# A change to a kernel

A Trainium2 kernel in raw Bass. Each change is traced through the code before it is run; then its result is given, and at the end why.

## The inputs

From the reference program:

~~~python
D_MODEL = 1024
BATCH = 1
SEQ = 512
DEPTH = 1
MEM_LEN = 256
HEAD_DIM = 64
ATTN_WIDTH = D_MODEL // 2
N_Q_HEADS = ATTN_WIDTH // HEAD_DIM
N_KV_HEADS = N_Q_HEADS // 4
Q_PER_KV = N_Q_HEADS // N_KV_HEADS
WINDOW = 128
BLOCK = 128
CONV_CH = D_MODEL // 4
CONV_WIDTH = 31
MEM_WIDTH = D_MODEL // 4
N_MEM_HEADS = MEM_WIDTH // HEAD_DIM
MIX_WIDTH = ATTN_WIDTH + CONV_CH + MEM_WIDTH
ROPE_THETA = 500000.0
ROPE_DIM = HEAD_DIM // 4
D_FF = 256 * math.ceil(8 * D_MODEL / 3 / 256)
EPS = 1e-6
Q_COLS = N_Q_HEADS * HEAD_DIM
KV_COLS = N_KV_HEADS * HEAD_DIM
GLU_COLS = 2 * CONV_CH
MQ_COLS = N_MEM_HEADS * HEAD_DIM
IN_COLS = Q_COLS + 2 * KV_COLS + GLU_COLS + MQ_COLS
SPLITS = [Q_COLS, Q_COLS + KV_COLS, Q_COLS + 2 * KV_COLS, Q_COLS + 2 * KV_COLS + GLU_COLS]
DEPTH_2 = 2
N_MIXERS = 2
N_HEADS = 16
N_KV_HEADS_2 = 4
GROUP = N_HEADS // N_KV_HEADS_2
IDX_HEADS = 8
IDX_DIM = 64
TOPK_MAX = 256
Q_BLOCK = 128
ROPE_THETA_2 = 10000.0
CONV_WIDTH_2 = 3
NORM_EPS = 1e-6
def setup_inputs(seed=0):
    out = dict(first_inputs(seed))
    for name, value in second_inputs(seed + 1).items():
        if name != "x":
            out[name + "_2"] = value
    return out
def setup_inputs(seed=0):
    import zlib
    import numpy as np
    out = dict(_drawn_inputs(seed))
    spreads = {}
    factors = {'g_q': 7.972,
     'g_k': 7.877,
     'sinks': 64.0,
     'b_dw': 3.859,
     'g_conv_ln': 2.918,
     'b_conv_ln': 8.0,
     'g_mem': 8.0,
     'g_mq': 8.0,
     'g_mk': 8.0,
     'norm1_g_2': 4.602,
     'norm2_g_2': 7.299,
     'attn_q_norm_g_2': 8.0,
     'attn_k_norm_g_2': 8.0,
     'idx_k_ln_g_2': 8.0,
     'idx_k_ln_b_2': 8.0}
    for name, (base, spread) in spreads.items():
        noise = np.random.default_rng([zlib.crc32(name.encode()), seed]).standard_normal(out[name].shape)
        drawn = base * np.exp(spread * noise) if base else spread * noise
        out[name] = __import__('jax').numpy.asarray(drawn.astype(out[name].dtype))
    for name, factor in factors.items():
        out[name] = (out[name] * factor).astype(out[name].dtype)
    return out
~~~

## The kernel

This version passes the check below. Parts that the changes do not touch are left out, as marked.

~~~python
from contextlib import ExitStack
import math
import numpy as np
import concourse.bass as bass
from concourse import mybir
ALU = mybir.AluOpType
ACT = mybir.ActivationFunctionType
F32 = mybir.dt.float32
F32R = mybir.dt.float32r
BF16 = mybir.dt.bfloat16
I32 = mybir.dt.int32
AX_X = mybir.AxisListType.X
P = 128
# ... lines 14 to 79 left out
    def at(self, key):
        assert self.keys[self.given] == key, (key, self.keys[self.given])
        self.given += 1
        return self.sem
def build(nc, A, out):
    ctx = ExitStack()
    with ctx:
# ... lines 87 to 102 left out
        ps = ctx.enter_context(nc.psum_tensor("ps", [P, 8 * T], F32))
# ... lines 104 to 116 left out
        (matsB, _, qB, kB, vB, qi, ki, _, dmask, score, relu, pB, pTB, qnB, hsB, hrB, ropB, kraw,
         ident16B, mask16B, qscB, qnsB, osbB) = \
            stage_memory([
                ("matsB", NMATS, F32), ("roomB", 2 * P, F32), ("qB", 8 * T, F32), ("kB", 2 * T, F32), ("vB", TT * 4 * HD, F32),
                ("qi", 4 * T, F32), ("ki", T, F32), ("roomB2", 2 * T, F32), ("dmask", 9 * P, BF16),
                ("score", 9 * P, F32), ("relu", 2 * T, F32), ("pB", 4 * T, F32),
                ("pTB", 4 * T, F32), ("qnB", 2 * T, F32), ("hsB", 2 * T, F32), ("hrB", T, F32), ("ropB", 2 * T, F32),
# ... lines 124 to 158 left out
        tab_one, tab_two, tab_sin, tab_cos = (ada_raw[:, n * T:(n + 1) * T] for n in range(4))
        def bank(n):
            return ps[:, n * T:(n + 1) * T]
        def chunk(t, k, width=T):
            return t[:, k * width:(k + 1) * width]
# ... lines 164 to 171 left out
        PAIRS_A = [("win", j, b) for j in range(4) for b in range(TT)] + [("mem", j, b) for j in range(2) for b in range(TT)]
        PAIRS_B = [("dsa", j, b) for b in range(TT) for j in range(8)]
        TILES_A = ["g0", "a0", "kA", "g1", "a1", "vA", "qA0", "qA1", "qA2", "qA3", "mq0", "mq1",
                   "mk0", "mk1", "mv0", "mv1"]
        TILES_B = ["ki", "wi", "qi0", "qi1", "qi2", "qi3", "vB0", "vB1", "kB0", "kB1"] + [f"qB{t}" for t in range(8)]
        first_job, at = {}, 0
# ... lines 178 to 263 left out
        def has_norm(t):
            return t[:2] in ("kA", "qA", "mq", "mk", "kB", "qB", "ki")
        def has_rope(t):
            return t[:2] in ("kA", "qA", "kB", "qB", "ki", "qi")
        def is_token_major(t):
            return t[:2] in ("vA", "mv", "vB", "wi")
        def is_query(t):
            return t[:2] in ("qA", "mq", "qB")
# ... lines 272 to 274 left out
        SCALED = [t for t in HEADS if is_query(t) or t[:2] == "qi"]
        def step_of_rope(t):
            if t == "ki":
                return 6
            at = (TILES_A if t in TILES_A else TILES_B).index(t)
# ... lines 280 to 283 left out
        ROPES = [t for tiles in (TILES_A, TILES_B) for m in range(len(tiles) + 4) for t in ropes_at(tiles, m)]
# ... lines 285 to 287 left out
        h_scaled = Marks(sem("h_scaled"), SCALED)
# ... lines 289 to 295 left out
        h_sin = Marks(sem("h_sin"), ROPES)
        h_roped = Marks(sem("h_roped"), ROPES)
        def ring_of(t):
            mine = [u for u in RINGED if (u in TILES_A) == (t in TILES_A)]
            return mine, mine.index(t)
# ... lines 301 to 303 left out
        def straight(t):
            if t in RINGED:
                return chunk(qnA if t in TILES_A else qnB, ring_of(t)[1] % 2)
            return {"kA": pA[:, 0:T], "ki": kraw[:, :], "kB0": chunk(pB, 2), "kB1": chunk(pB, 3)}[t]
        def turned(t):
            if t == "qB7":
                return relu[:, 0:T]
            if t in RINGED:
                return chunk(pTA if t in TILES_A else pTB, ring_of(t)[1] % 2)
            return {"kA": pA[:, T:2 * T], "ki": chunk(pTB, 2), "kB0": chunk(pTB, 2), "kB1": chunk(pTB, 3)}[t]
        def rot_sem(t):
            if t in RINGED:
                n = ring_of(t)[1]
                return rot_ring[n % 2 + (0 if t in TILES_A else 2)], 64 * (n // 2 + 1)
            return rot_key[t], 64
        def norm_columns(t, which):
            n = [u for u in NORMS if (u in TILES_A) == (t in TILES_A)].index(t)
            hr, count = (hrA if t in TILES_A else hrB), (2 * MT if t[:2] == "mk" else 2 * TT)
            return hr[:, which * 64 + n * 8:which * 64 + n * 8 + count]
        evac = Marks(sem("evac"), [t for t in TILES_A + TILES_B if is_token_major(t) or t == "ki" or t[0] == "g"])
        TURNED = [t for t in TILES_A + TILES_B if is_token_major(t)]
        v_turned = Marks(sem("v_turned"), TURNED)
        v_done = Marks(sem("v_done"), TURNED)
        def tile_bank(t):
            if t in TILES_B:
                return bank(TILES_B.index(t) % 4)
            m = TILES_A.index(t)
            return bank({0: 0, 1: 1, 2: 3, 3: 5}.get(m, (m + 1) % 2))
        def turn_bank(t):
            return bank(6) if t in TILES_A else tile_bank(t)
        def features_of(t):
            if t == "vA":
                return sig[:, :]
            if t[:2] == "mv":
                return sig[:, int(t[2]) * M:(int(t[2]) + 1) * M]
            return relu[0:8, 0:T] if t == "wi" else chunk(pB, int(t[2]))
        glu_done = Marks(sem("glu_done"), ["a0", "a1"])
        QUERIES = [t for t in TILES_A if is_query(t)], [t for t in TILES_B if is_query(t)]
        PAIRS = PAIRS_A + PAIRS_B
        HALVES = [pair + (half,) for pair in PAIRS for half in range(2)]
        GROUPS = [("a", n) for n in range(len(PAIRS_A) // 2)] + [("b", n) for n in range(len(PAIRS_B) // 2)]
        def keys_of(pair):
            return {"win": P if pair[2] == 0 else 2 * P, "mem": M, "dsa": (pair[2] + 1) * P}[pair[0]]
        def masked_by_dve(pair):
            return pair[0] == "dsa" and pair[2] == 3
        def group_of(pair):
            return GROUPS[PAIRS.index(pair) // 2]
        def first_pair(group):
            return PAIRS[2 * GROUPS.index(group)]
        def group_places(low, group):
            kind, j, b = first_pair(group)
            at = (GROUPS.index(group) % 2) * 2 * P
            scaled = (osbB if kind == "dsa" else osbA)[:, at:at + 2 * P]
            if kind == "dsa":
                return ((h_lo if low else h_hi)[:, j * T:(j + 2) * T].rearrange("p (k t) -> p k t", k=2)
                        [:, :, b * P:(b + 1) * P], scaled.rearrange("p (k t) -> p k t", k=2))
            return (oA_lo if low else oA_hi)[j if kind == "win" else 6 + j][:, b * P:(b + 2) * P], scaled
        def scores_of(pair, n):
            s = 2 * (PAIRS.index(pair) % 2)
            return ps[:, s * T:(s + 2) * T].rearrange("p (h k) -> p h k", h=2)[:, :, 0:n]
        def small2(what, pair):
            at = 4 * what + 2 * (PAIRS.index(pair) % 2)
            return small[:, at:at + 2]
        def small4(what, group):
            at = 16 + 16 * what + 4 * (GROUPS.index(group) % 4)
            return small[:, at:at + 4]
        def groups_at(at, pairs):
            last = len(pairs) - 4
            here = [at] if 0 <= at <= last and at % 2 == 0 else []
            return [group_of(pairs[n]) for n in here + ([last + 2] if at == last else [])]
        def summed(group):
            return bank(6 + GROUPS.index(group) % 2)[:, 0:2 * P]
        def spread_places(group):
            G = GROUPS.index(group)
            return bank(6 + G % 2)[:, 2 * P:4 * P], ada_raw[:, (G % 2) * T:(G % 2) * T + 2 * P]
        u_score = Marks(sem("u_score"), PAIRS)
        u_masked = Marks(sem("u_masked"), [p for p in PAIRS if masked_by_dve(p)])
        u_max = Marks(sem("u_max"), PAIRS)
        u_scaled = Marks(sem("u_scaled"), [p for p in PAIRS if p[0] == "win"])
        u_negmax = Marks(sem("u_negmax"), PAIRS)
        u_exp = Marks(sem("u_exp"), HALVES)
        u_turned = Marks(sem("u_turned"), PAIRS)
        u_pt_act = Marks(sem("u_pt_act"), PAIRS)
        SINKS = [g for g in GROUPS if first_pair(g)[0] == "win"]
        s_shift = Marks(sem("s_shift"), [p for p in PAIRS if p[0] == "win"])
        s_exp = Marks(sem("s_exp"), SINKS)
        s_sum = Marks(sem("s_sum"), SINKS)
        o_out = Marks(sem("o_out"), GROUPS)
        o_inv = Marks(sem("o_inv"), GROUPS)
        o_norm = Marks(sem("o_norm"), GROUPS)
        o_spread = Marks(sem("o_spread"), GROUPS)
        o_kept = Marks(sem("o_kept"), GROUPS)
        def low_by_pool(group):
            return group[0] == "b" and first_pair(group)[2] < TT - 1
        g_low = Marks(sem("g_low"), [g for g in GROUPS if low_by_pool(g)])
        G_ORDER = GROUPS[:len(PAIRS_A) // 2] + ["c0", "c1"] + GROUPS[len(PAIRS_A) // 2:]
        g_hi = Marks(sem("g_hi"), G_ORDER)
        g_lo = Marks(sem("g_lo"), [g for g in G_ORDER if not (g in GROUPS and low_by_pool(g))])
        IDX = [(b, h) for b in range(1, TT) for h in range(8)]
        i_score = Marks(sem("i_score"), IDX)
        i_relu = Marks(sem("i_relu"), IDX)
        i_sum = Marks(sem("i_sum"), IDX)
        TOPS = []
        for b in range(1, TT):
            TOPS += [(b, "tri")] + [(b, r, s) for r in range(ROUNDS) for s in ("max", "take")] + [(b, "mask")]
        top = Marks(sem("top"), TOPS)
# ... lines 410 to 412 left out
        TOP_EARLY = sum(before + between for before, between in TOPS_AT.values())
# ... lines 414 to 424 left out
        d_misc = Marks(sem("d_misc"),
                       ["geff0", "g0_scaled", "a0_scaled", "ident16A", "mask16A", "mem_rstd"] +
                       [("mem", k) for k in range(KC)] +
# ... lines 428 to 442 left out
        def query_column(pair):
            kind, j, b = pair
            return (j + 4 if kind == "mem" else j) * 2 * TT + b * 2
        def turned_and_kept(pair, pT, width):
            n, at = keys_of(pair), 2 * (PAIRS.index(pair) % 2) * width
            if pair[0] == "dsa":
# ... lines 449 to 452 left out
        def after(eng, marks, key):
            eng.wait_ge(marks.sem, marks.value[key])
        def after_nth(eng, marks, n):
            if n >= 0:
                eng.wait_ge(marks.sem, n + 1)
# ... lines 458 to 484 left out
        def unit_bank(u, what):
            at = (4 if u % 2 == 0 else 0) + "aebc".index(what)
# ... lines 487 to 516 left out
        def _(sp):
# ... lines 518 to 554 left out
            def swap_halves(t):
                if t in TILES_A:
                    sp.wait_ge(swaps_cleared, 1)
                if t in RINGED:
                    after(sp, h_scaled, t)
                    if before_in_ring(t):
                        after(sp, h_sin, before_in_ring(t))
                    if t == "qB7":
                        after(sp, i_sum, IDX[-1])
                else:
                    after(sp, h_normed, t)
                    if t == "kB0":
                        after(sp, h_sin, "ki")
                half = 8 if t in TILES_A else HD // 2
                for head in range(0, P, HD):
                    for to, of in ((head, head + half), (head + half, head)):
                        sp.dma_start(turned(t)[to:to + half, :], straight(t)[of:of + half, :]).then_inc(rot_sem(t)[0], 16)
            def mixer(tiles, mix, last, weights):
                J = first_job[mix]
                for j in range(len(tiles) + KC):
# ... lines 575 to 581 left out
                    due = [t for t in tiles if has_rope(t) and j == tiles.index(t) + {"q": 7, "k": 10 if t == "ki" else 9}[t[0]]]
# ... lines 583 to 597 left out
        def _(pool):
# ... lines 599 to 634 left out
            def tables(which, positions, freq, turn):
                pool.wait_ge(hid_done, (turn - 1) * FC + 12)
                if turn == 2:
                    after(pool, h_roped, "qA3")
# ... lines 639 to 643 left out
                def stands(step):
                    after(pool, g_misc, (which, step))
                    pool.wait_ge(hid_done, (turn - 1) * FC + 10 + (["pos"] + TAB).index(step))
# ... lines 647 to 650 left out
                pool.tensor_scalar(tab_two, tab_one, 1.0 / TWO_PI, ROUNDER, ALU.mult, ALU.add).then_inc(did("turns"), 1)
                stands("turns")
                pool.tensor_scalar(tab_two, tab_two, ROUNDER, None, ALU.subtract).then_inc(did("whole"), 1)
                for part, step, before in ((PI_A, "r1", "whole"), (PI_B, "r2", "r1"), (PI_C, "r3", "r2")):
                    stands(before)
                    pool.tensor_scalar(tab_sin, tab_two, part, None, ALU.mult).then_inc(did(step + "p"), 1)
                    stands(step + "p")
                    pool.tensor_tensor(tab_one, tab_one, tab_sin, ALU.subtract).then_inc(did(step), 1)
# ... lines 659 to 667 left out
            pool.dma_start(memx[:, :], A["mem"]).then_inc(stage_in, 16)
            pool.dma_start(matsA[:, :], A["mats"]).then_inc(stage_in, 16)
            def halve_memory(part, done, before):
                after(pool, g_misc, before)
                pool.tensor_tensor(qA[:, 0:part * M], qA[:, 0:part * M], qA[:, part * M:2 * part * M], ALU.add)\
# ... lines 673 to 694 left out
            after(pool, h_roped, "qA3")
# ... lines 696 to 701 left out
            for j in range(LEAD, len(TILES_B) + KC):
                if j == len(TILES_B) + LEAD:
                    turned_lows()
                if j == 9:
                    after(pool, h_roped, "qi3")
# ... lines 707 to 710 left out
                if 15 <= j <= 20:
                    after(pool, h_roped, f"qB{j - 15}")
                split(first_job["mixB"] + j)
            after(pool, h_roped, "qB7")
# ... lines 715 to 719 left out
        def _(pe):
# ... lines 721 to 779 left out
            def ffn(n):
# ... lines 781 to 816 left out
                def unit(i, e):
                    u = UNIT0[n] + e
                    m, F, g = nth_unit(n, u), n * FC + u, unit_job(n, u)
                    a, b, c = (unit_bank(u, what) for what in "abc")
# ... lines 821 to 888 left out
            def freed(tiles, m):
# ... lines 890 to 898 left out
                elif is_query(t) or t[:2] == "qi":
                    after(pe, h_scaled, t)
                else:
                    after(pe, h_gained, t)
            def tile_job(tiles, stage, m, n_norm, between):
# ... lines 904 to 908 left out
                mem = t[:2] in ("mk", "mv")
                if mem:
                    pe.wait_ge(mem_low, 1)
                for k in range(KC):
                    if ready:
                        ready(k)
                    if mem:
# ... lines 916 to 936 left out
            def head_sum(t, mats):
# ... lines 938 to 940 left out
                if t in TURNED_SQUARES:
# ... lines 942 to 945 left out
                    else:
                        after(pe, sq_kept, TURNED_SQUARES[TURNED_SQUARES.index(t) - 1])
# ... lines 948 to 952 left out
                if is_query(t):
# ... lines 954 to 957 left out
                    q = QUERIES[t[1] == "B"].index(t)
# ... lines 959 to 962 left out
                                       start=True, stop=True)
                    mm.then_inc(sq_read.at(t), 1)
                    return
                if h_std.value[t] > 1:
                    after(pe, h_std, h_std.keys[h_std.value[t] - 2])
                at = 64 + 8 * (h_std.value[t] - 1)
                for b in range(MT if t[:2] == "mk" else TT):
                    mm = pe.matmul(bank(4)[:, at + 2 * b:at + 2 * b + 2],
                                   hs[:, (n % 2) * T + b * P:(n % 2) * T + (b + 1) * P], mats[:, P:2 * P:HD],
                                   start=True, stop=True)
                mm.then_inc(sq_read.at(t), 1)
            def head_spread(t):
                after(pe, h_rstd, t)
                if t == "kA":
                    after(pe, evac, "g1")
                if t == "mk0":
                    after(pe, d_misc, ("mem", KC - 1))
                elif h_normed.value[t] > 1:
                    after(pe, h_normed, h_normed.keys[h_normed.value[t] - 2])
                rstd = norm_columns(t, 1)
                for b in range(MT if t[:2] == "mk" else TT):
                    for half in range(2):
                        mm = pe.matmul(bank(5)[half * HD:(half + 1) * HD, b * P:(b + 1) * P],
                                       rstd[:, 2 * b + half:2 * b + half + 1].to_broadcast([P, HD]), identity[:, :],
                                       start=True, stop=True)
                mm.then_inc(h_spread.at(t), 1)
            def attention(pairs, score, turn, values, sums, std, beside_exp):
                for u in range(len(pairs) + 5):
                    if u == 2:
                        after(pe, a_misc, std)
                        after(pe, u_score, pairs[1])
                        idle(beside_exp)
                    if u < len(pairs):
                        score(pairs[u])
                    if 2 <= u < len(pairs) + 2:
                        turn(pairs[u - 2])
                    if 3 <= u < len(pairs) + 3:
                        values(pairs[u - 3])
                        if u % 2 == 0:
                            group_spread(group_of(pairs[u - 3]))
                    sums(u)
            def pair_score(pair, q_of, k_of, ident, mask):
                X, n = PAIRS.index(pair), keys_of(pair)
                if X >= 2 and PAIRS[X - 2][0] in ("dsa", "win", "mem"):
                    after(pe, u_exp, PAIRS[X - 2] + (1,))
                to = scores_of(pair, n)
                for half in range(2):
                    rows = slice(half * HD, (half + 1) * HD)
                    mm = pe.matmul(to[:, half, :], q_of(rows), k_of(rows), start=True, stop=mask is None)
                if mask is not None:
                    for half in range(2):
                        mm = pe.matmul(to[:, half, :], ident, mask, start=False, stop=True)
                mm.then_inc(u_score.at(pair), 1)
            def turned_places(pair):
                n = keys_of(pair)
                if pair[0] == "dsa":
                    return [bank(4 + half)[:, 0:n] for half in range(2)]
                at = bank(4)
                return [at[:, half * n:(half + 1) * n] for half in range(2)]
            def pair_turn(pair, p, width, mats):
                X, n = PAIRS.index(pair), keys_of(pair)
                if X >= 1:
                    kept_before(PAIRS[X - 1])
                for half, to in enumerate(turned_places(pair)):
                    after(pe, u_exp, pair + (half,))
                    at = (2 * (X % 2) + half) * width
                    for c in range(n // P):
                        mm = pe.transpose(to[:, c * P:(c + 1) * P], p[:, at + c * P:at + (c + 1) * P], mats[:, 0:P])
                mm.then_inc(u_turned.at(pair), 1)
            def kept_before(pair):
                after(pe, u_pt_act, pair)
            def pair_values(pair, pT, width, values_of):
                X, n = PAIRS.index(pair), keys_of(pair)
                group = group_of(pair)
                G = GROUPS.index(group)
                kept_before(pair)
                if X % 2 == 0 and G >= 2:
                    after(pe, o_norm, GROUPS[G - 2])
                vs, second = [values_of(half) for half in range(2)], X % 2
                for c in range(len(vs[0])):
                    for half in range(2):
                        at = (2 * second + half) * width + c * P
                        mm = pe.matmul(summed(group)[half * HD:(half + 1) * HD, second * P:(second + 1) * P], vs[half][c],
                                       pT[:, at:at + P], start=c == 0, stop=c == len(vs[0]) - 1)
                if second:
                    mm.then_inc(o_out.at(group), 1)
            def group_spread(group):
                mats = matsA if group[0] == "a" else matsB
# ... lines 1051 to 1108 left out
            def scoreA(pair):
                kind, j, b = pair
                if PAIRS_A.index(pair) == 1:
                    after(pe, d_conv, (LEAVES_BANK[1], 1))
                if b == 0 and kind == "win":
                    after(pe, h_roped, f"qA{j}")
                if b == 0 and kind == "mem":
                    after(pe, h_normed, f"mk{j}")
                    after(pe, h_scaled, f"mq{j}")
                    after(pe, v_done, f"mv{j}")
                if kind == "win":
# ... lines 1120 to 1125 left out
            def valuesA(pair):
                kind, j, b = pair
                if kind == "win":
# ... lines 1129 to 1143 left out
            def index_pair(pair):
                I = IDX.index(pair[0])
                if I == 0:
                    after(pe, h_roped, "ki")
                if pair[0][0] == 1:
                    after(pe, h_roped, f"qi{pair[0][1] // 2}")
                after_nth(pe, i_relu, I - 1)
# ... lines 1151 to 1177 left out
            def scoreB(pair):
                _, j, b = pair
                n = (b + 1) * P
                if b == 0:
                    after(pe, h_roped, f"qB{j}")
# ... lines 1183 to 1185 left out
                pair_score(pair, lambda rows: qB[rows, j * T + b * P:j * T + (b + 1) * P],
# ... lines 1187 to 1198 left out
            after(pe, h_scaled, "qB7")
# ... lines 1200 to 1218 left out
        def _(act):
# ... lines 1220 to 1260 left out
            def tables(which, sign):
                after(act, g_misc, (which, "clamp"))
                act.activation(tab_sin, tab_one, ACT.Sin, scale=sign).then_inc(a_misc.at((which, "sin")), 1)
                act.activation(tab_two, tab_one, ACT.Abs).then_inc(a_misc.at((which, "abs")), 1)
                after(act, a_misc, (which, "abs"))
                act.activation(tab_cos, tab_two, ACT.Sin, bias=tiny[:, 1:2], scale=-1.0)\
# ... lines 1267 to 1437 left out
            def head_square(t, hs, src=None):
                n = h_sq.value[t] - 1
                W = M if t[:2] == "mk" else T
                after_nth(act, sq_read, n - 2)
# ... lines 1442 to 1445 left out
            def keep_squares(t):
                after(act, sq_read, t)
                turned_, first = bank(6 if t[1] == "B" else 7), QUERIES[t[1] == "B"].index(t) * 2 * TT
# ... lines 1449 to 1452 left out
            def head_scale(t, gain, dest):
                if t in RINGED and before_in_ring(t):
                    after(act, h_sin, before_in_ring(t))
                act.activation(dest, tile_bank(t), ACT.Copy, scale=gain).then_inc(h_scaled.at(t), 1)
# ... lines 1457 to 1469 left out
            def query_std(which, count):
                mine = [QUERIES[which == "B"].index(t) for t in TURNED_SQUARES if t[1] == which]
# ... lines 1472 to 1485 left out
            def exp_pair(pair, p, width, qsc):
                X, n = PAIRS.index(pair), keys_of(pair)
                after(act, u_negmax, pair)
                after_nth(act, u_turned, X - 2)
                q, group = query_column(pair), group_of(pair)
                if X >= 8:
                    after(act, o_inv, GROUPS[X // 2 - 4])
                for half in range(2):
                    at, to = (2 * (X % 2) + half) * width, 2 * (X % 2) + half
                    act.activation(p[:, at:at + n], scores_of(pair, n)[:, half, :], ACT.Exp,
                                   bias=small2(1, pair)[:, half:half + 1], scale=qsc[:, q + half:q + half + 1],
                                   accum_out=small4(2, group)[:, to:to + 1])\
                        .then_inc(u_exp.at(pair + (half,)), 1)
            def keep_turned(pair, pT, width):
                X, n = PAIRS.index(pair), keys_of(pair)
                after(act, u_turned, pair)
                after_nth(act, o_out, X // 2 - 1)
                act.activation(*turned_and_kept(pair, pT, width), ACT.Copy).then_inc(u_pt_act.at(pair), 1)
            def sink_exp(group):
                after(act, s_shift, PAIRS[2 * GROUPS.index(group) + 1])
# ... lines 1506 to 1510 left out
            def keep_spread(group):
                G, (of, to) = GROUPS.index(group), spread_places(group)
                after(act, o_spread, group)
                if group in (("a", 0), ("b", 0)):
                    after(act, h_roped, {"a": "qA3", "b": "qB7"}[group[0]])
# ... lines 1516 to 1518 left out
            def attention(pairs, p, width, pT, qsc, others):
                for u in range(len(pairs) + 5):
# ... lines 1521 to 1526 left out
                    if u < len(pairs):
                        exp_pair(pairs[u], p, width, qsc)
                        if u % 2 and pairs[u][0] == "win":
# ... lines 1530 to 1555 left out
            for m in range(2, len(TILES_A) + 1):
# ... lines 1557 to 1560 left out
                if is_query(t):
                    head_scale(t, col("g_q" if t[0] == "q" else "g_mq"), straight(t) if t[0] == "q" else chunk(mq, int(t[2])))
                elif t == "kA":
                    head_gain(t, col("g_k"), straight(t))
# ... lines 1565 to 1590 left out
                if m == 9:
                    after(act, d_misc, ("mem", KC - 1))
# ... lines 1593 to 1623 left out
            for m in range(2, len(TILES_B) + 1):
# ... lines 1625 to 1628 left out
                if t[:2] in ("qB", "qi"):
                    head_scale(t, col("g_q2") if t[:2] == "qB" else 1.0, straight(t))
                elif t[:2] == "kB":
                    head_gain(t, col("g_k2"), straight(t))
# ... lines 1633 to 1653 left out
                for b, h in index_step(m):
                    n = (b + 1) * P
                    I = IDX.index((b, h))
                    after(act, i_score, (b, h))
                    after_nth(act, i_sum, I - 2)
# ... lines 1659 to 1688 left out
        def _(dve):
# ... lines 1690 to 1697 left out
            def sum_x(r, j, parity):
                dve.wait_ge(sq_done, j + (8 * r + 1))
                dve.wait_ge(ss_done, j + ((KC + 1) * r + 1))
                dve.tensor_tensor(ssum[:, :], ssum[:, :], chunk(tmp, parity), ALU.add).then_inc(ss_done, 1)
# ... lines 1702 to 1705 left out
            def update_x(r, j, b, gates, job, i, step):
                dve.wait_ge(job_done, i * step + (job + 1 + RING))
                here = x[:, bass.ds(j * T, T)]
                dve.scalar_tensor_tensor(here, bank(b), gates[:, bass.ds(j, 1)], here, ALU.mult, ALU.add)\
# ... lines 1710 to 1715 left out
            def shift_through(n, q):
# ... lines 1717 to 1719 left out
                for k in range(KC):
# ... lines 1721 to 1723 left out
                    else:
                        after(dve, shift_acc, (n, q, k - 1))
                        dve.scalar_tensor_tensor(acc, w, shift_of(n)[:, k:k + 1], acc, ALU.mult, ALU.add)\
                            .then_inc(shift_acc.at((n, q, k)), 1)
            def norm(n, gain, shift):
# ... lines 1729 to 1746 left out
                for k in range(KC + 1):
# ... lines 1748 to 1756 left out
                    if k:
                        dve.wait_ge(h_hi_done, KC * n + k)
                        dve.scalar_tensor_tensor(chunk(h_lo, k - 1), fresh(n, k - 1, ring), shift[:, k - 1:k],
                                                 f32(chunk(h_hi, k - 1)), ALU.add, ALU.subtract)\
# ... lines 1761 to 1775 left out
            def gains(n, g, scale_at):
                dve.wait_ge(ada_done, (ADA_GROUPS.index(scale_at) + 1) * KC)
                dve.scalar_tensor_tensor(geff[:, n * KC:(n + 1) * KC], modc[:, scale_at * KC:(scale_at + 1) * KC], 1.0,
                                         col(g, 0, KC), ALU.add, ALU.mult).then_inc(d_misc.at(f"geff{n}"), 1)
            def ada_row(stage, r):
# ... lines 1781 to 1785 left out
                else:
                    dve.wait_ge(c_in, 16 * (ADA_STAGES.index(stage) + 1))
                to = ADA_ORDER[at]
                dve.tensor_tensor_reduce(ada_tile[slot], ada_tile[slot], c_row(stage), 1.0, col("ada_b", to), ALU.mult, ALU.add,
                                         modc[:, to:to + 1]).then_inc(ada_done, 1)
            def ffn(n, gain, shift, gates, next_gain=None):
# ... lines 1792 to 1794 left out
                def t_sums(k):
# ... lines 1796 to 1801 left out
                    dve.scalar_tensor_tensor(t_room(t_sum, k, 2), near[:, high], shift_gap[:, k:k + 1], far[:, high],
                                             ALU.add, ALU.subtract).then_inc(t_sum_done, 1)
                    dve.wait_ge(t_sum_done, first + 1)
                    dve.scalar_tensor_tensor(t_room(t_sum, k, 1), far[:, high], up_shift, t_room(t_sum, k, 0),
                                             ALU.add, ALU.subtract).then_inc(t_sum_done, 1)
                    dve.wait_ge(t_sum_done, first + 3)
                    dve.scalar_tensor_tensor(t_room(t_sum, k, 3), far[:, low], up_shift, t_room(t_sum, k, 1),
                                             ALU.add, ALU.subtract).then_inc(t_sum_done, 1)
# ... lines 1810 to 1813 left out
                def third_sum(u, i):
# ... lines 1815 to 1818 left out
                    dve.tensor_tensor(sum_room(n), raw_half(n, u, 0), raw_half(n, u, 2), ALU.add).then_inc(w_sum_done, 1)
                def first_sum(u, i):
                    dve.wait_ge(w_sum_done, i * 8 + (4 * nth_unit(n, u) + W_SUM["S3"]))
                    dve.tensor_tensor(raw_half(n, u, 2), raw_half(n, u, 2), raw_half(n, u, 3), ALU.add).then_inc(w_sum_done, 1)
                def second_sum(u, i):
                    dve.wait_ge(first_lo_done, i * 2 + (nth_unit(n, u) + 1))
                    dve.wait_ge(w_sum_done, i * 8 + (4 * nth_unit(n, u) + W_SUM["S1"]))
                    dve.tensor_tensor(raw_half(n, u, 0), raw_half(n, u, 0), raw_half(n, u, 2), ALU.add).then_inc(w_sum_done, 1)
                def fourth_sum(u, i):
                    dve.wait_ge(w_sum_done, i * 8 + (4 * nth_unit(n, u) + W_SUM["S2"]))
                    dve.tensor_tensor(raw_half(n, u, 1), raw_half(n, u, 1), raw_half(n, u, 0), ALU.add).then_inc(w_sum_done, 1)
# ... lines 1830 to 1853 left out
                def raw_both():
# ... lines 1855 to 1861 left out
                    else:
                        dve.wait_ge(silu_done, n * FC + 1)
                        after(dve, d_misc, f"shift{2 * n}")
                        dve.scalar_tensor_tensor(chunk(hid_whole, 0), chunk(tmp, 2), shift_out(2 * n, 1), chunk(tmp, 0),
                                                 ALU.add, ALU.mult).then_inc(hid_done, 1)
# ... lines 1867 to 1873 left out
                def unit(i, e, last=False):
# ... lines 1875 to 1889 left out
                    dve.tensor_tensor(unit_bank(u, "e"), kept_part(u, "S3"), kept_part(u, "S1"), ALU.add).then_inc(up_sum_done, 1)
# ... lines 1891 to 1896 left out
                    dve.tensor_tensor(both, both, gate_banks(u), ALU.add).then_inc(gate_sum_done, 1)
# ... lines 1898 to 2012 left out
                for i in range(KC // 4):
                    for s in range(4):
                        if stage == "outC" or i * 4 + s + LEAD >= KC:
                            if i * 4 + s + LEAD == KC:
                                dve.wait_ge(w_lo_done, J + KC + RING)
                            if r >= 4 and i * 4 + s + LEAD in (KC, KC + 1):
                                shift_through(r, i * 4 + s + LEAD - KC)
                            if i * 4 + s < KC - 1:
                                lead(J + s, i)
                        if stage == "outB" and i * 4 + s == 0:
                            dve.wait_ge(ada_done, 5 * KC)
                        if stage == "outC" and i * 4 + s == 0:
                            dve.wait_ge(ada_done, ADA_ROWS)
                        update_x(r, i * 4 + s, s, gates, J + s, i, 4)
                        sum_x(r, i * 4 + s, s % 2)
                        raw_low(r, i * 4 + s, next_gain)
                lead(J + 3, KC // 4 - 1)
            def narrow(which, mats, ident, mask):
                at = MATS["mask"][0]
                dve.tensor_copy(ident[:, :], mats[:, 0:P]).then_inc(d_misc.at("ident16" + which), 1)
                dve.tensor_copy(mask[:, :], mats[:, at:at + 2 * P]).then_inc(d_misc.at("mask16" + which), 1)
            def head_rstd(t):
                after(dve, h_std, t)
                dve.reciprocal(norm_columns(t, 1), norm_columns(t, 0)).then_inc(h_rstd.at(t), 1)
            def head_norm(t, dest):
                W = M if t[:2] == "mk" else T
                after(dve, h_spread, t)
                if t == "ki":
                    dve.scalar_tensor_tensor(dest, dest, col("ln_g"), bank(5), ALU.mult, ALU.mult)\
                        .then_inc(d_misc.at("ki_g"), 1)
                    after(dve, d_misc, "ki_g")
                    dve.tensor_scalar(dest, dest, col("ln_b"), None, ALU.add).then_inc(h_normed.at(t), 1)
                else:
                    after(dve, h_gained, t)
                    dve.tensor_tensor(dest, dest, bank(5)[:, 0:W], ALU.mult).then_inc(h_normed.at(t), 1)
            def head_rope(t, rop, dest):
                before = ROPES.index(t) - 1
                after(dve, h_scaled if t in RINGED else h_normed, t)
                after_nth(dve, h_roped, before)
                dve.tensor_tensor(chunk(rop, 0), straight(t), tab_cos, ALU.mult)
                dve.wait_ge(*rot_sem(t))
                dve.tensor_tensor(chunk(rop, 1), turned(t), tab_sin, ALU.mult).then_inc(h_sin.at(t), 1)
                after(dve, h_sin, t)
                dve.tensor_tensor(dest, chunk(rop, 0), chunk(rop, 1), ALU.add).then_inc(h_roped.at(t), 1)
            def query_inverse(which, count, qsc, qns):
                after(dve, a_misc, "std" + which)
                dve.reciprocal(qinv[:, 0:count], qstd[:, 0:count]).then_inc(d_misc.at("qinv" + which), 1)
                after(dve, d_misc, "qinv" + which)
                dve.tensor_scalar(qsc[:, 0:count], qinv[:, 0:count], SCALE, None, ALU.mult)\
                    .then_inc(d_misc.at("qsc" + which), 1)
                dve.tensor_scalar(qns[:, 0:count], qinv[:, 0:count], -SCALE, None, ALU.mult)\
                    .then_inc(d_misc.at("qns" + which), 1)
                after(dve, d_misc, "qns" + which)
            def pair_max(pair, qns):
                n, q = keys_of(pair), query_column(pair)
                top_, shift = small2(0, pair), small2(1, pair)
                after(dve, u_score, pair)
                if masked_by_dve(pair):
                    at = starts[pair[2]]
                    if pair[1] == 0:
                        after(dve, top, (pair[2], "mask"))
                    dve.tensor_tensor(scores_of(pair, n), scores_of(pair, n),
                                      dmask[:, at:at + n].unsqueeze(1).to_broadcast([P, 2, n]), ALU.add)\
                        .then_inc(u_masked.at(pair), 1)
                    after(dve, u_masked, pair)
                dve.tensor_reduce(top_, scores_of(pair, n), AX_X, ALU.max).then_inc(u_max.at(pair), 1)
                after(dve, u_max, pair)
                if pair[0] != "win":
                    dve.tensor_tensor(shift, top_, qns[:, q:q + 2], ALU.mult).then_inc(u_negmax.at(pair), 1)
                    return
                j = pair[1]
                group, second = group_of(pair), PAIRS.index(pair) % 2
                sink = sink8[:, j:j + 5:4]
                dve.tensor_tensor(top_, top_, qns[:, q:q + 2], ALU.mult).then_inc(u_scaled.at(pair), 1)
                after(dve, u_scaled, pair)
                dve.scalar_tensor_tensor(shift, sink, -1.0, top_, ALU.mult, ALU.min).then_inc(u_negmax.at(pair), 1)
                after(dve, u_negmax, pair)
                dve.tensor_tensor(small4(0, group)[:, 2 * second:2 * second + 2], sink, shift, ALU.add)\
                    .then_inc(s_shift.at(pair), 1)
            def keep_turned(pair, pT, width):
                X = PAIRS.index(pair)
                after(dve, u_turned, pair)
                after_nth(dve, o_out, X // 2 - 1)
                dve.tensor_copy(*turned_and_kept(pair, pT, width)).then_inc(u_pt_dve.at(pair), 1)
            def group_inverse(group):
                total, inverse, sums = small4(0, group), small4(1, group), small4(2, group)
                after(dve, u_exp, PAIRS[2 * GROUPS.index(group) + 1] + (1,))
                if first_pair(group)[0] == "win":
                    after(dve, s_exp, group)
                    dve.tensor_tensor(total, total, sums, ALU.add).then_inc(s_sum.at(group), 1)
# ... lines 2103 to 2106 left out
            def group_norm(group):
                G, (_, scaled), (_, spread) = GROUPS.index(group), group_places(False, group), spread_places(group)
                after(dve, o_out, group)
                after(dve, o_kept, group)
                if G >= 2:
                    before = GROUPS[G - 2]
                    after(dve, *((g_low if low_by_pool(before) else g_lo), before))
# ... lines 2114 to 2163 left out
            def conv_tap(t, c):
                src = glu[:, c * (PAD_A + T) + t:c * (PAD_A + T) + t + T]
                w = col("w_dw", c * CONV_A + t)
                if t == 0:
                    after(dve, glu_done, f"a{c}")
                    dve.tensor_scalar(bank(2 + c), src, w, col("b_dw", c), ALU.mult, ALU.add).then_inc(d_conv.at((t, c)), 1)
                else:
                    after(dve, d_conv, (t - 1, c))
                    dve.scalar_tensor_tensor(chunk(conv, c) if t >= LEAVES_BANK[c] else bank(2 + c), src, w,
                                             chunk(conv, c) if t > LEAVES_BANK[c] else bank(2 + c),
                                             ALU.mult, ALU.add).then_inc(d_conv.at((t, c)), 1)
            done = 0
            for m in range(2, len(TILES_A) + 1):
# ... lines 2177 to 2203 left out
                for r in ropes_at(TILES_A, m):
                    head_rope(r, ropA, kA[:, :] if r == "kA" else chunk(qA, int(r[2])))
                if m == 8:
                    after(dve, p_misc, "mem_spread")
                    for k in range(KC):
                        dve.scalar_tensor_tensor(chunk(memx, k, M), chunk(memx, k, M), col("g_mem", k), bank(5)[:, 0:M],
                                                 ALU.mult, ALU.mult).then_inc(d_misc.at(("mem", k)), 1)
                n = TILES_A[m - 2]
                if n in h_normed.value:
                    head_norm(n, straight(n) if n == "kA" else chunk(mk, int(n[2]), M))
                if m == 14:
                    query_inverse("A", 8 * len(QUERIES[0]), qscA, qnsA)
            def conv_part(u):
                if 1 <= u <= LATE_TAPS:
                    conv_tap(CONV_A - LATE_TAPS - 1 + u, 1)
                if u in (LATE_TAPS + 4, LATE_TAPS + 5):
                    after(dve, p_misc, "conv_total")
                    for c in [u - LATE_TAPS - 4]:
                        dve.scalar_tensor_tensor(chunk(conv, c), bank(5), -1.0 / (2 * P), chunk(conv, c), ALU.mult,
                                                 ALU.add).then_inc(d_misc.at(f"ctr{c}"), 1)
                if u == LATE_TAPS + 7:
                    after(dve, a_misc, "conv_sq1")
                    dve.tensor_tensor(chunk(hsA, 0), chunk(hsA, 0), chunk(hsA, 1), ALU.add).then_inc(d_misc.at("conv_sqs"), 1)
# ... lines 2227 to 2248 left out
            def index_sum(b, h):
                n = (b + 1) * P
                I = IDX.index((b, h))
# ... lines 2252 to 2257 left out
                else:
                    after(dve, i_sum, (b, h - 1))
                    dve.scalar_tensor_tensor(s, r, w, s, ALU.mult, ALU.add).then_inc(i_sum.at((b, h)), 1)
            def take_top(b, r):
                n = (b + 1) * P
                s = score[:, starts[b]:starts[b] + n]
                if r == 0:
                    after(dve, i_sum, (b, 7))
                    at = MATS["mask"][0] + P
                    dve.tensor_tensor(s[:, n - P:n], s[:, n - P:n], matsB[:, at:at + P], ALU.add)\
                        .then_inc(top.at((b, "tri")), 1)
                after(dve, top, (b, "tri") if r == 0 else (b, r - 1, "take"))
                dve.max(top8[:, :], s).then_inc(top.at((b, r, "max")), 1)
                after(dve, top, (b, r, "max"))
                dve.match_replace(s, top8[:, :], s, TAKEN).then_inc(top.at((b, r, "take")), 1)
                if r == ROUNDS - 1:
                    after(dve, top, (b, r, "take"))
                    dve.tensor_scalar(dmask[:, starts[b]:starts[b] + n], s, TAKEN / 2, MASKED, ALU.is_gt, ALU.mult)\
                        .then_inc(top.at((b, "mask")), 1)
            narrow("B", matsB, ident16B, mask16B)
            done = 0
            for m in range(2, len(TILES_B) + 1):
                if m == 2:
                    after(dve, p_misc, "ki_total")
                    dve.scalar_tensor_tensor(kraw[:, :], bank(6), -1.0 / HD, kraw[:, :], ALU.mult, ALU.add)\
                        .then_inc(d_misc.at("ki_ctr"), 1)
                n = "ki" if m == 4 else TILES_B[m - 2]
                if n in h_rstd.value and m > 4:
                    head_rstd(n)
                if m == 4:
                    after(dve, a_misc, ("tabB", "cos"))
                for r in ropes_at(TILES_B, m):
                    head_rope(r, ropB, ki[:, :] if r == "ki" else
                              chunk({"kB": kB, "qB": qB, "qi": qi}[r[:2]], int(r[2])))
                if m == 4:
                    head_rstd("ki")
                for part in range(2):
                    rounds = TOPS_AT.get(m, (0, 0))[part]
                    for b, r in ROUND_LIST[done:done + rounds]:
                        take_top(b, r)
                    done += rounds
                    for b, h in index_slot(m, part):
                        index_sum(b, h)
                if n in h_normed.value and m > 3:
                    head_norm(n, straight(n))
            def topB(u):
                if u == 1:
                    head_rope("qB7", ropB, chunk(qB, 7))
                at = TOP_EARLY + sum(n for v, n in TOPS_IN_PAIRS.items() if v < u)
                for b, r in ROUND_LIST[at:at + TOPS_IN_PAIRS.get(u, 0)]:
                    take_top(b, r)
            query_inverse("B", 8 * len(QUERIES[1]), qscB, qnsB)
            attention(PAIRS_B, qnsB, topB)
            after(dve, d_misc, "geff1")
            project("outB", 4, modc[:, 2 * KC:3 * KC], geff[:, KC:2 * KC])
            ffn(2, geff[:, KC:2 * KC], modc[:, 3 * KC:4 * KC], modc[:, 5 * KC:6 * KC], geff[:, 2 * KC:3 * KC])
            norm(5, geff[:, 2 * KC:3 * KC], modc[:, 6 * KC:7 * KC])
            for l in range(2):
                dve.memset(zc[:, l * (PAD_B + T):l * (PAD_B + T) + PAD_B], 0.0)
            J = first_job["mixC"]
            for i in range(2):
                for q in range(12):
                    if i or q:
                        lead(J + q, i, 12)
                    tile = 12 * i + q
                    for r in range(sum(ADA_AT["mixC"][0][:tile]), sum(ADA_AT["mixC"][0][:tile + 1])):
                        ada_row("mixC", r)
                    if (i, q) == (0, 0):
                        dve.wait_ge(job_done, J + 2 + RING)
                        dve.tensor_tensor(chunk(c_sb, 0), bank(0), ssum[:, :], ALU.mult).then_inc(d_misc.at("c_scaled"), 1)
                        dve.tensor_tensor(zc[:, PAD_B:PAD_B + T], bank(1), ssum[:, :], ALU.mult)\
                            .then_inc(d_misc.at("z_scaled"), 1)
                    l, role = q // 3, q % 3
                    z0 = (l % 2) * (PAD_B + T)
                    y = chunk(tap, l % 2)
                    if role == 1:
                        dve.wait_ge(c_done, i * 4 + (l + 3))
                        dve.wait_ge(job_done, i * 12 + (J + q + 1 + RING))
                        dve.wait_ge(tap_done, i * 12 + (3 * l + 1))
                        z = zc[:, z0 + PAD_B:z0 + PAD_B + T]
                        if (i, q) == (0, 1):
                            after(dve, d_misc, "z_scaled")
                            dve.scalar_tensor_tensor(z, z, shift_out(5, 1), chunk(c_sb, 0), ALU.add, ALU.mult).then_inc(z_done, 1)
                        else:
                            dve.tensor_tensor(z, chunk(c_sb, l % 2), bank(q % 4), ALU.mult).then_inc(z_done, 1)
                        dve.wait_ge(z_done, i * 4 + (l + 3))
                        for t in range(CONV_B):
                            w = cols[:, bass.ds(i * (4 * CONV_B) + (COLS["conv_w"][0] + l * CONV_B + t), 1)]
                            z = zc[:, z0 + t:z0 + t + T]
                            if t == 0:
                                dve.wait_ge(y_lo_done, i * 4 + (l + 1))
                                dve.tensor_scalar(y, z, w, None, ALU.mult).then_inc(tap_done, 1)
                            else:
                                dve.wait_ge(tap_done, i * 12 + (3 * l + t + 4))
                                dve.scalar_tensor_tensor(y, z, w, y, ALU.mult, ALU.add).then_inc(tap_done, 1)
# ... lines 2353 to 2381 left out
def tiles(w, cols=P):
# ... lines 2383 to 2389 left out
def layout(v):
# ... lines 2391 to 2411 left out
    a["mem"] = np.ascontiguousarray(g["mem"][0].T.reshape(KC, P, M).transpose(1, 0, 2)).reshape(P, KC * M)
# ... lines 2413 to 2455 left out
~~~

## The check

Each version is built for the chip and then run in the instruction-level simulator with its race detector on. The run must end, and the outputs must be finite and agree with the reference within bounds. A version can fail by a data race, a semaphore race, a deadlock, NaN or inf, wrong values, a read of memory that it has not written, or a refusal by the build. The simulator fills memory that was never written with NaN and refuses most reads of bytes that still belong to an earlier tile.

## Change 1, to the kernel above

~~~diff
--- before.py
+++ after.py
@@ -358,11 +358,15 @@
                 return ((h_lo if low else h_hi)[:, j * T:(j + 2) * T].rearrange("p (k t) -> p k t", k=2)
                         [:, :, b * P:(b + 1) * P], scaled.rearrange("p (k t) -> p k t", k=2))
             return (oA_lo if low else oA_hi)[j if kind == "win" else 6 + j][:, b * P:(b + 2) * P], scaled
+        def scores_back(pair):
+            return 4 if keys_of(pair) <= 2 * P else 2
         def scores_of(pair, n):
+            if scores_back(pair) == 4:
+                return bank(PAIRS.index(pair) % 4)[:, 0:2 * n].rearrange("p (h k) -> p h k", h=2)
             s = 2 * (PAIRS.index(pair) % 2)
             return ps[:, s * T:(s + 2) * T].rearrange("p (h k) -> p h k", h=2)[:, :, 0:n]
         def small2(what, pair):
-            at = 4 * what + 2 * (PAIRS.index(pair) % 2)
+            at = 8 * what + 2 * (PAIRS.index(pair) % 4)
             return small[:, at:at + 2]
         def small4(what, group):
             at = 16 + 16 * what + 4 * (GROUPS.index(group) % 4)
@@ -1003,8 +1007,8 @@
                     sums(u)
             def pair_score(pair, q_of, k_of, ident, mask):
                 X, n = PAIRS.index(pair), keys_of(pair)
-                if X >= 2 and PAIRS[X - 2][0] in ("dsa", "win", "mem"):
-                    after(pe, u_exp, PAIRS[X - 2] + (1,))
+                if X >= scores_back(pair):
+                    after(pe, u_exp, PAIRS[X - scores_back(pair)] + (1,))
                 to = scores_of(pair, n)
                 for half in range(2):
                     rows = slice(half * HD, (half + 1) * HD)
~~~

### Trace

1. The diff, hunk by hunk.
 - New `scores_back(pair)`: 4 for at most 256 keys, else 2.
 - `scores_of`: for depth 4, both halves go in one PSUM bank, `X % 4`, at columns 0..n-1 and n..2n-1. Otherwise the old two-bank form stays.
 - `small2`: offset `8 * what + 2 * (X % 4)` in `small`.
 - `pair_score`: the wait moves from `u_exp` of X-2 to `u_exp` of X-scores_back.

2. Which pairs change? With T = 512 and TT = 4, `PAIRS_A` holds 16 win pairs (X 0..15) and 8 mem pairs (16..23). `PAIRS_B` has b outermost: X 24..31 with 128 keys, 32..39 with 256, 40..47 with 384, 48..55 with 512. Depth 4 therefore holds for X 0..39. `2 * n` is 256 or 512 columns, at most one 2 KiB bank, so shape and bounds hold.

3. Is bank reuse ordered?
 - Pair 4 uses bank 0 and waits for pair 0's second exp; a middle pair, 21, uses bank 1 and waits for 17.
 - At the seam, pair 40 takes banks 0 and 1, last held by 36 and 37, and waits for `u_exp` of 38, a later mark on the same counter. Pair 41 takes banks 2 and 3, held by 38 and 39, and waits for 39. Pair 55 waits for 53 as before.
 - ACT's queue is strict FIFO, and each exp carries its own increment on that counter. The seam closes.

4. Are the first pairs safe against earlier owners? Pair 1 now takes bank 1, which pair 0 formerly took with no later wait. Pairs 2 and 3 take banks 2 and 3 after `after(pe, d_conv, (LEAVES_BANK[1], 1))`, issued at pair 1. In B, pairs 24..27 touch each bank no earlier than pairs 24 and 25 did, behind `after(pe, h_scaled, "qB7")`. The index-score banks are left out, but no bank is entered earlier than before.

5. Does `small2` collide? Printed callers use `what` 0 and 1: columns 0..7 and 8..15. `small4` begins at 16. Slot X % 4 is rewritten by `pair_max` after `u_score` of X, which follows `u_exp` of X-4 at depth 4 and of X-2 at depth 2. So the bias is read before it is replaced. Any unseen user of columns 8..15 cannot be judged.

6. Do the accumulation groups survive sharing a bank? The lines are
 `mm = pe.matmul(to[:, half, :], q_of(rows), k_of(rows), start=True, stop=mask is None)` for both halves, then `mm = pe.matmul(to[:, half, :], ident, mask, start=False, stop=True)` for both halves.
 Formerly half 0 and half 1 were T columns apart, in different banks. For X = 0 (n = 128) the sequence in bank 0 is now:
 - half 0, start: all bits of the bank cleared, columns 0..127 written and their bits set;
 - half 1, start: all bits cleared again, columns 128..255 written and set. Half 0's data stay but its bits are clear;
 - half 0 mask, no start: bits clear on columns 0..127, so the mask overwrites the scores;
 - half 1 mask: bits set, so it adds correctly.
 The Trainium skill, on PSUM, states this: the clear spans the whole 2 KiB bank on the written quadrants, and a second open group's first matmul makes the first group's next matmul overwrite, without an error. Both outputs cover 128 partitions, so all four quadrants are hit.

7. Is a mask really passed? The bodies of `scoreA` and `scoreB` that pass it are partly left out. `narrow` builds `ident16` and `mask16` for both sets, and `masked_by_dve` covers only dsa b = 3, leaving the causal masks of other dsa blocks and the window mask to this path. `pair_max` applies no mask to win pairs. So win pairs, and dsa pairs with b = 0 and 1, very plausibly lose half 0's scores. Pairs with `mask` None are unaffected by this overwrite.

8. What follows? Half 0 holds only mask values. The maximum, the exp and the sum stay finite, and the weights no longer depend on q·k. Even heads get a nearly flat average over permitted keys. With gains scaled by about 8, this is far from the reference.

9. Is there also a PE conflict? `rows` is 0..63 for half 0 and 64..127 for half 1, so the two q·k matmuls sit on different row tiles and now write one bank. The same skill page calls concurrent writes of this kind a collision on silicon. Whether this simulator flags two TensorE instructions in queue order is not settled here.

10. Weighing: the bits cleared by half 1's start are certain on every schedule wherever a mask is passed; the row-tile collision is possible and may go unreported. Slot reuse and waits hold. The forecast is a completed run with finite, wrong attention outputs.

Verdict before the run: it gives wrong values (chance of passing: 4 in 100).

### Result

The version failed with a data race.

~~~text
PsumBankConflict: PSUM bank conflict (core 0): PE WRITE(ps) and the earlier PE WRITE(ps) both use PSUM bank 0, partitions 0-31, and nothing orders them: the earlier instruction is PE instruction #2651 and engine PE is only synchronized with PE instructions through #2648. PSUM collision: two Tensor Engine matmuls from different row tiles (stationary operands at SBUF partitions 0 and 64, tiling mode 64x128) write the same PSUM bank quadrant (partitions 0-127 and 0-127) without ordering. The PE array runs different row tiles of one tiling mode concurrently; on trn2 this is NRT error 1004 (PSUM_COLLISION) at 4 or more fp32 columns per matmul and silently wrong sums at 1-2 columns.
Prior Instruction I-2803 :  PE Matmult wait:S[h_roped]>=2 out=[dt.float32@ps_set:[[4096, 128], [1, 128]]] in=[dt.float32@kA_set:[[512, 64], [1, 128]], dt.float32@qA_set:[[2048, 64], [1, 128]]] start_tensor_calc=True stop_tensor_calc=False tile_size=(64, 128) tile_position=(0, 0) 
Current Instruction I-2804 :  PE Matmult out=[dt.float32@ps_set+128:[[4096, 128], [1, 128]]] in=[dt.float32@kA_set+32768:[[512, 64], [1, 128]], dt.float32@qA_set+131072:[[2048, 64], [1, 128]]] start_tensor_calc=True stop_tensor_calc=False tile_size=(64, 128) tile_position=(64, 0) 
~~~

## Trying a fix

Step 9 found this: I-2803 and I-2804 are the two halves' q·k matmuls, at row tiles 0 and 64, both in bank 0; PE is synchronized only through #2648. A repair that keeps both halves in one bank must order the halves and also end half 0's group first, which cures step 6.

~~~diff
--- before.py
+++ after.py
@@ -382,4 +382,5 @@
             return bank(6 + G % 2)[:, 2 * P:4 * P], ada_raw[:, (G % 2) * T:(G % 2) * T + 2 * P]
         u_score = Marks(sem("u_score"), PAIRS)
+        u_first = Marks(sem("u_first"), [p for p in PAIRS if scores_back(p) == 4])
         u_masked = Marks(sem("u_masked"), [p for p in PAIRS if masked_by_dve(p)])
         u_max = Marks(sem("u_max"), PAIRS)
@@ -1011,10 +1012,14 @@
                     after(pe, u_exp, PAIRS[X - scores_back(pair)] + (1,))
                 to = scores_of(pair, n)
+                one_bank = scores_back(pair) == 4
                 for half in range(2):
                     rows = slice(half * HD, (half + 1) * HD)
+                    if half == 1 and one_bank:
+                        after(pe, u_first, pair)
                     mm = pe.matmul(to[:, half, :], q_of(rows), k_of(rows), start=True, stop=mask is None)
-                if mask is not None:
-                    for half in range(2):
+                    if mask is not None:
                         mm = pe.matmul(to[:, half, :], ident, mask, start=False, stop=True)
+                    if half == 0 and one_bank:
+                        mm.then_inc(u_first.at(pair), 1)
                 mm.then_inc(u_score.at(pair), 1)
             def turned_places(pair):
~~~

Half 1 starts only after the last matmul of half 0 has completed, so the row tiles cannot meet in a bank. Half 0's mask is added before half 1's start clears the bits, and the finished data stay. The wait is on an earlier PE instruction, so it cannot deadlock. Risks are one more semaphore among an unseen total, and unseen users of `small` columns 8 to 15 or of banks 0 to 3; these seem modest. Chance of passing: 84 in 100.

The patched version passed the check.

The run confirms that the patched version passes in the simulator; it was not run on a chip. The patch cures the reported fault and keeps the four-pair depth. It gives up overlap between the two halves' q·k matmuls in pairs with one bank. Putting half 0's mask before half 1's `start=True` addresses step 6, but no run tested that hunk alone. It is not the only cure for step 6, as "must" in the try suggests: with the halves in different banks, as before the change, half 1's `start=True` does not clear half 0's bits. The printed code shows no other place to mend.

## Why change 1 failed

The deciding rule is on the Trainium skill's PSUM page: different row tiles may not access one bank at the same time, and software has to order them. Before the change the halves were T = 512 fp32 columns apart, one full bank each, so the two row tiles of a pair never shared a bank. A chip would meet this fault too: the page measured error 1004 for such writes at this width.

The trace in hindsight. Step 9 found the right pair, then dropped it: "Whether this simulator flags two TensorE instructions in queue order is not settled here." Step 10 ranked it as only possible and forecast a completed run; the run stopped at this conflict instead. The PSUM page says software must order row tiles, and PE queue order does not do so. The printed `rows` and the two adjacent matmuls with no wait settled it, and the check names a race detector. It is also met first, at half 1's first matmul, before any mask matmul.

Steps 6 to 8 describe a second fault, and the bit rule supports it wherever a mask is passed. `start_tensor_calc=True stop_tensor_calc=False` on both instructions shows the reported window pair has one, since `stop=mask is None`. No run showed the wrong values. The patched version does not have this fault, because half 0's group ends before half 1's start, and that start clears bits, not data.

Step 8's "Even heads" is not supported: for a window pair, `sink = sink8[:, j:j + 5:4]` gives the two halves sink columns j and j + 4, not an even and an odd neighbour.

To carry over. When a change packs outputs of matmuls of one tiling mode whose contraction rows start at different SBUF partitions into one PSUM bank on the same 32-partition quadrants, check that each row tile keeps its own bank or is ordered by a wait or an explicit drain; PE queue order is not enough. Then check whether one group's `start=True` clears the other's bits while that group is still open.
